# A change to a kernel

A Trainium2 kernel in raw Bass. Each change is traced through the code before it is run; then its result is given, and at the end why.

## The inputs

From the reference program:

~~~python
D_MODEL = 1024
BATCH = 1
SEQ = 256
DEPTH = 2
GRID_W = 64
CTX_LEN = 256
ROPE_BASE = 10000.0
EPS = 1e-6
N_MOD = 6
N_EVEN = (DEPTH + 1) // 2
N_ODD = DEPTH // 2
ATTN_BLK = 128
CONV_W = 4
CONV_PAD = (2, 1)
MLA_HEADS = 8
MLA_NOPE = 64
MLA_ROPE = 32
MLA_QK = MLA_NOPE + MLA_ROPE
MLA_V = 64
MLA_Q_RANK = 384
MLA_KV_RANK = 256
LRU_WIDTH = 512
LRU_BLOCKS = 8
LRU_BLOCK_DIM = LRU_WIDTH // LRU_BLOCKS
LRU_C = 8.0
AB_IN = MLA_Q_RANK + MLA_KV_RANK + MLA_ROPE + 2 * LRU_WIDTH
AB_OUT = MLA_HEADS * MLA_V + LRU_WIDTH
SWA_HEADS = 8
SWA_KV_HEADS = 2
SWA_HD = 64
WINDOW = 128
SSD_HEADS = 8
SSD_HD = 64
SSD_INNER = SSD_HEADS * SSD_HD
SSD_STATE = 128
SSD_GROUPS = 2
SSD_CHUNK = 128
SSD_CONV_DIM = SSD_INNER + 2 * SSD_GROUPS * SSD_STATE
CD_IN = SWA_HEADS * SWA_HD + 2 * SWA_KV_HEADS * SWA_HD + SSD_INNER + SSD_CONV_DIM + 2 * SSD_HEADS
CD_OUT = SWA_HEADS * SWA_HD + SSD_INNER
N_EXPERTS = 32
N_GROUPS = 4
EXPERTS_PER_GROUP = N_EXPERTS // N_GROUPS
TOP_K = 2
~~~

The reference program's inputs, by name, type and shape:

~~~text
x: float32 [1, 256, 1024]
c: float32 [1, 1024]
ctx: float32 [1, 256, 1024]
c_ctx: float32 [1024]
ada_w: float32 [2, 1024, 6144]
ada_b: float32 [2, 6144]
norm1_g: float32 [2, 1024]
norm2_g: float32 [2, 1024]
ab_w_in: float32 [1, 1024, 1696]
ab_w_out: float32 [1, 1024, 1024]
mla_q_norm_g: float32 [1, 384]
mla_w_q_up: float32 [1, 384, 768]
mla_kv_norm_g: float32 [1, 256]
mla_w_kv_up: float32 [1, 256, 1024]
mla_q_head_g: float32 [1, 96]
mla_k_head_g: float32 [1, 96]
lru_conv_w: float32 [1, 4, 512]
lru_conv_b: float32 [1, 512]
lru_w_a: float32 [1, 2, 8, 64, 64]
lru_b_a: float32 [1, 2, 512]
lru_w_x: float32 [1, 2, 8, 64, 64]
lru_b_x: float32 [1, 2, 512]
lru_lambda: float32 [1, 2, 512]
cd_w_in: float32 [1, 1024, 2320]
cd_w_out: float32 [1, 1024, 1024]
swa_q_head_g: float32 [1, 64]
swa_k_head_g: float32 [1, 64]
swa_sink: float32 [1, 8]
ssd_conv_w: float32 [1, 4, 1024]
ssd_conv_b: float32 [1, 1024]
ssd_a_log: float32 [1, 2, 8]
ssd_dt_bias: float32 [1, 2, 8]
ssd_d: float32 [1, 2, 8]
ssd_norm_g: float32 [1, 512]
router_w: float32 [1024, 32]
router_b: float32 [32]
moe_w_gate: float32 [2, 32, 1024, 512]
moe_w_up: float32 [2, 32, 1024, 512]
moe_w_down: float32 [2, 32, 512, 1024]
~~~

## The kernel

This version passes the check below. Parts that the changes do not touch are left out, as marked.

~~~python
import numpy as np
from contextlib import ExitStack
import concourse.bass as bass
from concourse import mybir
F32 = mybir.dt.float32
I32 = mybir.dt.int32
U32 = mybir.dt.uint32
ALU = mybir.AluOpType
ACT = mybir.ActivationFunctionType
AX = mybir.AxisListType
P = 128
D = 1024
KC = D // P
SEQ = 256
NT = 4
LT = SEQ // P
T = NT * P
NMOD = 6
EPS = 1e-6
BANK = 512
QR, KVR, RP = 384, 256, 32
NH, NOPE, QK, VD = 8, 64, 96, 64
LRU = 512
TM = QR + KVR + RP
HD = 64
KVH = 2
ST = 128
NE, NG, EPG, TOPK, DE = 32, 4, 8, 2, 512
# ... lines 29 to 31 left out
BIG = 1.0e30
BIGKEY = 1.0e4
class Chain:
    def __init__(self, engine, sem):
        self.engine, self.sem, self.n = engine, sem, 0
    def step(self, ins):
        self.n += 1
        ins.then_inc(self.sem, 1)
        self.engine.wait_ge(self.sem, self.n)
# ... lines 41 to 53 left out
class Core:
    def __init__(self, nc, ctx, ins, outs):
        self.nc, self.ctx, self.i, self.o = nc, ctx, ins, outs
        self.n_sem, self.stage_sems = 0, []
        def sb(name, n, dt=F32, rows=P):
            return ctx.enter_context(nc.sbuf_tensor("sb_" + name, [rows, n], dt))
        self.ring = [sb("ring0", 12288), sb("ring1", 12288)]
        self.x_flat = sb("x", NT * D)
        self.h_flat = sb("h", NT * D)
        self.ht_flat = sb("ht", NT * D)
        self.scr = sb("scratch", 15360)
        self.x = cut(self.x_flat, 0, NT, D)
        self.h = cut(self.h_flat, 0, NT, D)
        self.ht = cut(self.ht_flat, 0, KC, T)
        self.ident = sb("ident", P)
        self.cols_ab = sb("cols_ab", 49)
        self.cols_cd = sb("cols_cd", 44)
        self.stat = sb("stat", 184)
        self.bound = sb("bound", 2 * NE + 2, I32, 1)
        self.slot = sb("slot", 2 * NT, U32)
        self.wsel = sb("wsel", 2 * NT)
        self.ps = [ctx.enter_context(nc.psum_tensor(f"bank{b}", [P, BANK], F32)) for b in range(8)]
        self.mod = nc.dram_tensor("mod", [2, 2 * NMOD * D], F32).ap()
        self.sorted_out = nc.dram_tensor("sorted_out", [(MAXB[0] + 1) * MB, D], F32).ap()
        self.act_chain = Chain(nc.scalar, self.sem("act_chain"))
        self.dve_chain = Chain(nc.vector, self.sem("dve_chain"))
        self.pool_chain = Chain(nc.gpsimd, self.sem("pool_chain"))
        self.stage_sems = []
    def sem(self, name):
        self.n_sem += 1
        handle = self.nc.alloc_semaphore(name=f"{name}_{self.n_sem}")
        self.stage_sems.append(handle)
        return handle
    def done_semaphores(self, keep):
        done = [x for x in self.stage_sems if x not in keep]
# ... lines 89 to 92 left out
class Modulation:
    CH = NMOD * D // BANK
    Q = P // 32
    def __init__(self, c, segments, ring, tables, condk):
        self.c, self.segments = c, segments
        self.chunks = [(layer, ch) for layer, lo, hi in segments for ch in range(lo, hi)]
        self.n = len(self.chunks)
        self.ring = [cut(r, at, KC, BANK) for r, at in ring]
        self.scales = [a for a, (_, ch) in enumerate(self.chunks) if ch // 2 % 3 == 1]
        self.bias = tables[:, 0:self.n * P]
        self.gain = tables[:, self.n * P:(self.n + len(self.scales)) * P]
        self.n_loads = self.Q * (len(segments) + len(self.scales) // 2)
        self.condk = cut(condk, 0, KC, 32)
        self.silu = cut(c.stat, 160, 2, KC)
# ... lines 107 to 110 left out
        step, v = self.c.dve_chain.step, self.c.nc.vector
# ... lines 112 to 116 left out
        layer, ch = self.chunks[a]
# ... lines 118 to 133 left out
    def product(self, a, bank):
        w = self.ring[a % len(self.ring)]
        for k in range(KC):
            for q in range(self.Q):
                last = self.c.nc.tensor.matmul(self.c.ps[bank][32 * q:32 * q + 32, 0:P], self.condk[:, k, :], w[:, k, q * P:(q + 1) * P],
                                               start=k == 0, stop=k == KC - 1)
        return last
    def finish(self, a, bank, done):
        v = self.c.nc.vector
        part = self.bias[:, a * P:(a + 1) * P]
        last = v.tensor_tensor(part, self.c.ps[bank][:, 0:P], part, ALU.add)
        if a in self.scales:
            self.c.dve_chain.step(last)
            g = self.scales.index(a)
            last = v.scalar_tensor_tensor(part, part, 1.0, self.gain[:, g * P:(g + 1) * P], ALU.add, ALU.mult)
        last.then_inc(done, 1)
# ... lines 150 to 172 left out
    streams = [(c.ident[:], i["ident"]), (c.x[:, 0:LT, :], i["x"].rearrange("b (t p) d -> p (b t) d", p=P)),
               (c.x[:, LT:NT, :], i["ctx"].rearrange("b (t p) d -> p (b t) d", p=P))]
# ... lines 175 to 177 left out
    product, row_done, stored = c.sem("ada_product"), c.sem("ada_row_done"), c.sem("mod_stored")
# ... lines 179 to 183 left out
        c.sem(x) for x in ("mod_columns_in", "eps_set", "square_means", "roots_ready", "rows_scaled", "x_turned"))
# ... lines 185 to 237 left out
            def turn(s):
                for b in range(4):
                    if s == 1:
                        pe.wait_ge(row_done, b + 1)
                    elif b == 3:
                        pe.wait_ge(rows_copied, 2)
                    for t in range(s * LT, (s + 1) * LT):
                        pe.wait_ge(scaled, t + 1)
                        for k in (2 * b, 2 * b + 1):
                            last = nc.tensor.transpose(c.bank(turn_bank(s, b), 2, LT, P)[:, k % 2, t % LT, :], c.h[:, t, k::KC], c.ident[:])
                    last.then_inc(turned, 1)
# ... lines 249 to 285 left out
def mod_row(c, stream, layer, slot, n=1):
    at = (layer * NMOD + slot) * D
    return c.mod[stream, at:at + n * D].partition_broadcast(P)
# ... lines 289 to 293 left out
    nc, step = c.nc, c.dve_chain.step
# ... lines 295 to 297 left out
    nc, step = c.nc, c.dve_chain.step
# ... lines 299 to 311 left out
def conv_channels(c, dst, src, m, w_cols, b_col, width, streams=2):
    nc, step = c.nc, c.dve_chain.step
    out, src = dst[:, m, :].rearrange("p (s t) -> p s t", s=2)[:, 0:streams], src[:, m, 0:streams]
# ... lines 315 to 322 left out
    nc, step = c.nc, c.dve_chain.step
# ... lines 324 to 331 left out
    nc, step = c.nc, c.dve_chain.step
# ... lines 333 to 346 left out
        self.gr = cut(c.scr, 4768, 4, T)
        self.wq = cut(c.scr, 6816, QR // P, NH * QK)
        self.wkv = cut(c.scr, 9120, KVR // P, NH * (NOPE + VD))
        self.kt = cut(c.scr, 11168, NH, T)
# ... lines 351 to 358 left out
        self.sp = [c.scr[:, 15272 + 8 * j:15280 + 8 * j] for j in range(3)]
        self.qt = cut(c.ht_flat, 0, NH, T)
        self.wo = cut(c.ring[1], 0, KC, D)
# ... lines 362 to 369 left out
        self.attn_t = cut(c.scr, 6816, 4, T)
        self.p = cut(c.scr, 2688, 4, T)
        self.pt = cut(c.h_flat, 2048, 4, 4, P)
CHUNKS_AB = [(TM, LRU), (0, QR), (TM + LRU, LRU), (QR, KVR + RP)]
def project_lru_stage(c, m, w_in):
    nc, i = c.nc, c.i
    S = c.sem
    cb = c.cols_ab
    NB = 4
    units = [(0, j, m.xrp[:, j, :, 2:2 + SEQ]) for j in range(4)]
# ... lines 380 to 383 left out
    product, out_a, out_v = S("proj_product"), S("proj_copied_act"), S("proj_copied_dve")
# ... lines 385 to 388 left out
        S(x) for x in ("log_a_ready", "tanh_ready", "a_ready", "root_in_ready", "root_ready", "lru_gate_gelu"))
# ... lines 390 to 394 left out
    def source(u):
        dst = units[u][2]
        src = c.ps[u % NB][:, 0:int(np.prod(dst.shape[1:]))]
        return src.rearrange("p (a b) -> p a b", b=dst.shape[2]) if len(dst.shape) == 3 else src
    with nc.Block() as block:
        @block.sync
        def _(sp):
            sp.wait_ge(zeroed, 1)
            for d in range(2):
                for g, name in enumerate(("lru_w_a", "lru_w_x")):
                    for half in range(2):
                        src = i[name][0, d].rearrange("(j two) r q -> two r j q", two=2)[half]
# ... lines 407 to 417 left out
        def _(pe):
            def project(u):
                ch, idx, _ = units[u]
                if idx == 0:
                    pe.wait_ge(w_in[ch % 3], 16 * (ch // 3 + 1))
                if u >= NB:
                    copied(pe, u - NB)
                w = cut(c.ring[1], (ch % 3) * KC * BANK, KC, CHUNKS_AB[ch][1])
                for k in range(KC):
                    if ch % 2:
                        lhs, rhs = c.ht[:, k, idx * P:(idx + 1) * P], w[:, k, :]
                    else:
                        lhs, rhs = w[:, k, idx * P:(idx + 1) * P], c.ht[:, k, :]
                    last = nc.tensor.matmul(c.ps[u % NB][:, 0:rhs.shape[1]], lhs, rhs, start=k == 0, stop=k == KC - 1)
                last.then_inc(product, 1)
# ... lines 433 to 479 left out
        def _(dve):
# ... lines 481 to 495 left out
            def scan(d):
# ... lines 497 to 499 left out
                turn = slice(None, None, -1) if d else slice(None)
                for stream in (1, 0):
                    cols = slice(stream * SEQ, (stream + 1) * SEQ)
# ... lines 503 to 540 left out
def mla_stage(c, m, md):
    nc, i = c.nc, c.i
    S = c.sem
    lat_sum, lat_mean, lat_root, lat_norm, lat_turned, cq_t, ckv_t = (
        S(x) for x in ("latent_sums", "latent_mean", "latent_root", "latent_normed", "latent_turned", "cq_turned_copied", "ckv_turned_copied"))
    up, up_out, mean_r, root_r, head_ready, head_turned, head_copied = (
        S(x) for x in ("up_product", "up_copied", "head_mean", "head_root", "head_ready", "head_turned", "head_t_copied"))
# ... lines 548 to 550 left out
    ada_product, ada_done, stored = S("ada_product"), S("ada_row_done"), S("mod_stored")
    lat = c.stat[:, 0:8]
    ss = c.stat[:, 8:16]
    rows = [w.rearrange("p (h f) -> p h f", h=NH) for w in m.work]
# ... lines 555 to 561 left out
    with nc.Block() as block:
# ... lines 563 to 580 left out
        def _(pe):
# ... lines 582 to 594 left out
            def project(n):
                t = n % NT
                if n >= 2:
                    pe.wait_ge(up_out, n - 1)
                for q, b in enumerate(up_banks(n)):
                    if n < NT:
                        for k in range(QR // P):
                            last = nc.tensor.matmul(c.ps[b][:, 0:4 * QK], m.cqt[:, k, t * P:(t + 1) * P],
                                                    m.wq[:, k, q * 4 * QK:(q + 1) * 4 * QK], start=k == 0, stop=k == QR // P - 1)
                    else:
                        for k in range(KVR // P):
                            last = nc.tensor.matmul(c.ps[b][:], m.ckvt[:, k, t * P:(t + 1) * P],
                                                    m.wkv[:, k, q * BANK:(q + 1) * BANK], start=k == 0, stop=k == KVR // P - 1)
                last.then_inc(up, 1)
# ... lines 609 to 611 left out
            for n in range(N):
                for a in ada_chunks(n):
                    pe.wait_ge(ada_in[a % R], 16 * (a // R + 1))
                    if a >= 2:
                        pe.wait_ge(ada_done, a - 1)
                    md.product(a, 2 + a % 2).then_inc(ada_product, 1)
# ... lines 618 to 626 left out
        def _(act):
# ... lines 628 to 631 left out
            act.sem_inc(lat_sum, 1)
# ... lines 633 to 637 left out
            def copy_up(n):
# ... lines 639 to 642 left out
                for q, b in enumerate(up_banks(n)):
                    if n < NT:
                        last = nc.scalar.activation(m.work[n % 2][:, q * 4 * QK:(q + 1) * 4 * QK], c.ps[b][:, 0:4 * QK], ACT.Copy)
                    else:
                        src = c.bank(b, 4, NOPE + VD)
# ... lines 648 to 651 left out
                act.sem_inc(up_out, 1)
# ... lines 653 to 658 left out
            for n in range(N):
                t = n % NT
                act.wait_ge(head_turned, n + 1)
                dst_t = m.qt if n < NT else m.kt
# ... lines 663 to 665 left out
                act.sem_inc(head_copied, 1)
# ... lines 667 to 671 left out
        def _(dve):
# ... lines 673 to 676 left out
            dve.sem_inc(lat_mean, 1)
# ... lines 678 to 688 left out
            for n in range(N):
# ... lines 690 to 692 left out
                if n >= NT:
                    step(v.tensor_copy(w3[:, :, NOPE:], m.tm[:, t, QR + KVR:TM].unsqueeze(1).to_broadcast([P, NH, RP])))
                head_norm(c, w3, m.qg if n < NT else m.kg, sq3, ss, NH, QK, mean_r, root_r, n)
                if t < LT:
                    t1, t2 = (m.sq[:, j * 128:(j + 1) * 128].rearrange("p (h a f) -> p h a f", h=NH, a=2) for j in range(2))
                    rope(c, w3[:, :, NOPE:], m.rope[:, 0, t], m.rope[:, 1, t], t1, t2, NH, RP // 4)
                dve.sem_inc(head_ready, 1)
# ... lines 700 to 706 stand in the diff
    scored, masked, nmax_r, exp_r, p_ready, turned, pt_ready, product, out_r = (
        c.sem(x) for x in ("scored", "masked", "negative_max", "exp_done", "probs_ready", "probs_turned", "probs_t_copied", "pv_product", "attn_copied"))
# ... lines 709 to 724 stand in the diff
                        sp.wait_ge(tables_in, 16 * md.n_loads)
                    md.load_weights(sp, a, ada_in[a])
            if sp_work:
                sp_work(sp)
            if md:
                R = len(md.ring)
                for a in range(R, md.n):
                    sp.wait_ge(ada_product, a - R + 1)
                    md.load_weights(sp, a, ada_in[a % R])
                sp.wait_ge(ada_done, md.n)
# ... lines 735 to 743 left out
        def _(pe):
# ... lines 745 to 750 left out
            def turn(u):
                pe.wait_ge(p_ready, u + 1)
                if u >= 2:
                    pe.wait_ge(pt_ready, u - 1)
                for k in keys(u):
                    last = nc.tensor.transpose(c.bank(4 + u % 2, 4, P)[:, k, :], p[:, u % 4, k * P:(k + 1) * P], c.ident[:])
                last.then_inc(turned, 1)
            def values(j):
                pe.wait_ge(pt_ready, 2 * j + 2)
                if j:
                    pe.wait_ge(out_r, j)
                for k in keys(2 * j):
                    for half in range(2):
                        u = 2 * j + half
                        last = nc.tensor.matmul(c.ps[6][half * 64:half * 64 + 64, 0:P], v_of(units[u][0], k), pt[:, u % 4, k, :],
                                                start=k == units[u][2], stop=k == NT - 1)
                last.then_inc(product, 1)
            score(0)
            score(1)
            for j in range(pairs):
# ... lines 771 to 788 stand in the diff
            def exponential(u):
                h, t, k0 = units[u]
# ... lines 791 to 796 left out
                if sink is not None:
                    nc.scalar.activation(es[s], nm[s], ACT.Exp, bias=sink[:, h:h + 1]).then_inc(den_r, 1)
            exponential(0)
            exponential(1)
            for u in range(n):
                act.wait_ge(turned, u + 1)
                if u >= 4:
                    act.wait_ge(product, u // 2 - 1)
                k0 = units[u][2]
                nc.scalar.activation(pt[:, u % 4, k0:NT, :], c.bank(4 + u % 2, 4, P)[:, k0:NT, :], ACT.Copy).then_inc(pt_ready, 1)
# ... lines 807 to 809 left out
        def _(dve):
            step = c.dve_chain.step
            def maximum(u):
# ... lines 813 to 829 left out
                dve.sem_inc(nmax_r, 1)
            def copy_out(j):
                h, t, _ = units[2 * j]
                dve.wait_ge(product, j + 1)
                nc.vector.tensor_copy(dst_t[:, h // 2, t * P:(t + 1) * P], c.ps[6][:, 0:P]).then_inc(out_r, 1)
# ... lines 835 to 838 left out
            for u in range(n):
# ... lines 840 to 848 left out
                    maximum(u + 2)
# ... lines 850 to 863 stand in the diff
        self.nt = nt = NT if layer == 0 else LT
        self.small_in = c.sem("router_in")
        self.rows_in = c.sem("mod_rows_in")
        self.gu_in = [c.sem(f"gate_up_in{j}") for j in range(RING)]
        self.down_in = [c.sem(f"down_in{j}") for j in range(RING)]
        self.semaphores = [self.small_in, self.rows_in, *self.gu_in, *self.down_in]
# ... lines 870 to 875 left out
        self.before = cut(c.scr, 320, 2, P)
        o = 576
        n = NT * NE
        self.sc, self.bi, self.oh0, self.oh1, self.oh, self.rank, self.tmp = (cut(c.scr, o + j * n, NT, NE) for j in range(7))
# ... lines 880 to 883 left out
        self.which = c.scr[:, o + 192:o + 224].bitcast(U32).rearrange("p (t e) -> p t e", e=8)
# ... lines 885 to 891 left out
        self.key, self.place, self.back, self.ahead = (c.scr[:, 2064 + 32 * j:2096 + 32 * j] for j in range(4))
        self.sums = cut(c.scr, 2192, 3, NE)
        self.prior, self.spare = c.scr[:, 1960:1992], c.scr[:, 1992:2024]
# ... lines 895 to 900 left out
        self.pairs = cut(c.scr, 2448, 2, nt, NE)
        self.over = cut(c.scr, 2448, NE, nt * P // MB)
        self.rows = [cut(c.scr, 15360 - 2 * D * (nt // LT - s), 2, D) for s in range(nt // LT)]
# ... lines 904 to 910 left out
        self.yb = [c.scr[j * MB:(j + 1) * MB, 1216:1216 + D] for j in range(YB)]
        tails = [flat[:, 2 * D + k * D:2 * D + (k + 1) * D] for flat in (c.x_flat, c.h_flat) for k in range(2)]
        places = [[c.ht_flat[:, k * D:(k + 1) * D] for k in range(DE // P)], tails]
        self.spare_down = {RING + a: (place, c.sem(f"spare_down_in{a}")) for a, place in enumerate(places[:1 + layer])}
# ... lines 915 to 924 stand in the diff
        S(x) for x in ("part_logits", "part_copied", "router_logits", "router_scores", "experts_chosen", "ranks", "ident_stacked"))
    compared, load_ranks, placed, sums_ready = (S(x) for x in ("loads_compared", "load_ranks", "experts_placed", "places_summed"))
    streams = range(nt // LT)
# ... lines 928 to 951 stand in the diff
            load_matrix(c, m, sp, 2, 2, "moe_w_up")
            sp.wait_ge(h_ready, nt)
            load_matrix(c, m, sp, 2, 2, "moe_w_down")
            sp.wait_ge(part_logits, len(streams))
            load_spare_down(c, m, sp, RING)
        if pool_work:
            @block.gpsimd
            def _(pool):
                pool_work(pool)
# ... lines 961 to 967 stand in the diff
            def evict(s, banks):
                for b in banks:
                    act.wait_ge(turned, 4 * s + b + 1)
                    for k in (2 * b, 2 * b + 1):
                        last = nc.scalar.activation(c.ht[:, k, s * W:(s + 1) * W], c.bank(4 + b, 2, W)[:, k % 2, :], ACT.Identity,
                                                    bias=m.modcol[:, s, 0, k:k + 1], scale=m.modcol[:, s, 1, k:k + 1])
                    last.then_inc(ht_ready, 1)
            act.wait_ge(eps_set, 1)
            act.wait_ge(cols_in, 16 * len(streams))
# ... lines 977 to 981 left out
            for s in streams:
                act.wait_ge(part_logits, s + 1)
                nc.scalar.activation(m.part[:, s * W:(s + 1) * W], c.ps[3 * s][:, 0:W], ACT.Copy).then_inc(part_copied, 1)
            act.wait_ge(logits, 1)
# ... lines 986 to 999 stand in the diff
                for b in range(4):
                    if s > 0 and t % LT == 0:
                        pe.wait_ge(ht_ready, 4 * (s - 1) + b + 1)
                    for k in (2 * b, 2 * b + 1):
                        last = nc.tensor.transpose(c.bank(4 + b, 2, LT, P)[:, k % 2, t % LT, :], c.h[:, t, k::KC], c.ident[:])
                    if t % LT == LT - 1:
                        last.then_inc(turned, 1)
            def part_product(s):
                if s == last_stream:
                    pe.wait_ge(ht_ready, 4 * s + 2)
# ... lines 1010 to 1031 stand in the diff
                pe.wait_ge(part_copied, s + 1)
                for t in range(s * LT, (s + 1) * LT):
# ... lines 1034 to 1043 left out
            nc.tensor.matmul(c.ps[4][:, 0:NE], m.before[0:NE, 1, :], m.ahead[0:NE, :], start=True, stop=True)
            nc.tensor.matmul(c.ps[5][0:NE, 0:1], m.ahead[0:NE, :], m.before[0:NE, 1, 0:1], start=True, stop=True).then_inc(load_ranks, 1)
            pe.wait_ge(placed, 1)
            nc.tensor.matmul(c.bank(6, 3, NE), m.before[0:NE, 1, :], m.sums[0:NE, :, :], start=True, stop=True).then_inc(sums_ready, 1)
# ... lines 1048 to 1060 stand in the diff
                v.tensor_scalar(c.h[:, t, :], c.x[:, t, :], ss[:, t:t + 1], None, ALU.mult).then_inc(scaled, 1)
            def rows(t):
                g = m.rows[t // LT]
                dve.wait_ge(turned, 4 * (t // LT) + 4)
                step(v.tensor_tensor(c.h[:, t, :], c.h[:, t, :], g[:, 1, :], ALU.mult))
                v.tensor_tensor(c.h[:, t, :], c.h[:, t, :], g[:, 0, :], ALU.add).then_inc(h_ready, 1)
# ... lines 1067 to 1077 left out
                go(v.memset(m.prior[:, e:e + 1], key))
            wait()
# ... lines 1080 to 1096 stand in the diff
                for k in (2 * b, 2 * b + 1):
                    last = v.tensor_scalar(c.ht[:, k, last_stream * W:nt * P], c.bank(4 + b, 2, W)[:, k % 2, :],
                                           m.modcol[:, last_stream, 1, k:k + 1], m.modcol[:, last_stream, 0, k:k + 1], ALU.mult, ALU.add)
                last.then_inc(ht_odd, 1)
            dve.wait_ge(m.rows_in, 16 * len(streams))
# ... lines 1102 to 1147 left out
            v.tensor_scalar(m.ahead[0:NE, :], m.key[0:NE, :], m.key_col[0:NE], None, ALU.is_lt).then_inc(compared, 1)
# ... lines 1149 to 1169 left out
def load_matrix(c, m, sp, e, j, name):
    at = slice(e, e + 1) if isinstance(e, int) else bass.ds(e, 1)
    if name == "moe_w_down":
        dst, src, done = m.down[j], c.i[name].rearrange("l e (p k) n -> l p e (k n)", k=DE // P), m.down_in[j]
    else:
        dst, src, done = m.gu[j][:, int(name == "moe_w_up")], c.i[name].rearrange("l e (p k) n -> l p e (k n)", k=KC), m.gu_in[j]
    sp.dma_start(dst.rearrange("p k n -> p (k n)"), src[m.layer][:, at, :].rearrange("p e n -> p (e n)")).then_inc(done, 16)
def load_spare_down(c, m, sp, e):
    src = c.i["moe_w_down"].rearrange("l e (p k) n -> l e p (k n)", k=DE // P)[m.layer, e]
    place, done = m.spare_down[e]
    for half in range(2):
# ... lines 1181 to 1185 left out
        sp.dma_start(dst, src[:, lo * D:hi * D]).then_inc(done, 16)
# ... lines 1187 to 1192 left out
def load_rows(c, m, sp):
    for s in range(m.nt // LT):
        sp.dma_start(m.rows[s].rearrange("p a b -> p (a b)"), mod_row(c, s, m.layer, 3, 2)).then_inc(m.rows_in, 16)
# ... lines 1196 to 1200 left out
def experts_stage(c, m, used=()):
    nc, nt = c.nc, m.nt
    S = c.sem
    gathered, xt_ready, gu_product, silu_r, hm_ready, hmt_ready, y_product, y_copied = (
        S(x) for x in ("rows_gathered", "rows_turned", "gate_up_product", "silu_ready", "hidden_ready", "hidden_turned",
                       "down_product", "block_out_copied"))
# ... lines 1207 to 1213 left out
    def bound(engine, e, low, high):
        at = slice(e, e + 1) if isinstance(e, int) else bass.ds(e, 1)
# ... lines 1216 to 1343 left out
def combine_stage(c, m, layer, tiles, out=None):
    nc = c.nc
    gate_in, gathered, added = c.sem("moe_gate_in"), [c.sem(f"rows_gathered{t}") for t in tiles], c.sem("rows_added")
    stored = c.sem("out_stored")
    streams = sorted({t // LT for t in tiles})
# ... lines 1349 to 1376 left out
def combine_norm_stage(c, m, tiles, prefetch):
    nc = c.nc
    S = c.sem
    streams = sorted({t // LT for t in tiles})
# ... lines 1381 to 1383 left out
    gate_in, gathered, weighed, added = S("moe_gate_in"), [S(f"rows_gathered{t}") for t in tiles], S("first_rows_weighed"), S("rows_added")
    cols_in, eps_set, means, roots, scaled, turned, act_evicted, dve_evicted = (
        S(x) for x in ("mod_columns_in", "eps_set", "square_means", "roots_ready", "rows_scaled", "x_turned", "ht_even", "ht_odd"))
    with nc.Block() as block:
# ... lines 1388 to 1439 left out
        def _(dve):
            step, v = c.dve_chain.step, nc.vector
            def add(t):
                dve.wait_ge(weighed, t + 1)
                y0, y1 = m.pair[:, t, 0, :], m.pair[:, t, 1, :]
                step(v.scalar_tensor_tensor(y0, y1, c.wsel[:, NT + t:NT + t + 1], y0, ALU.mult, ALU.add))
                step(v.tensor_tensor(y0, y0, m.gate[:, t // LT, :], ALU.mult))
                v.tensor_tensor(c.x[:, t, :], c.x[:, t, :], y0, ALU.add).then_inc(added, 1)
            def scale(s):
                of_stream = ss[:, s * LT:(s + 1) * LT]
                dve.wait_ge(roots, s + 1)
                step(v.reciprocal(of_stream, of_stream))
                for t in range(s * LT, (s + 1) * LT):
                    v.tensor_scalar(c.h[:, t, :], c.x[:, t, :], ss[:, t:t + 1], None, ALU.mult).then_inc(scaled, 1)
# ... lines 1454 to 1493 left out
        self.qt = cut(c.scr, 7360, NH, SEQ)
        self.kt = cut(c.scr, 9408, KVH, T)
        self.y_t = cut(c.scr, 10432, 4, SEQ)
# ... lines 1497 to 1504 left out
        self.sink = c.scr[:, o + 256:o + 264]
# ... lines 1506 to 1511 left out
        self.sp = [cut(c.scr, o + 128 + 64 * j, NT, 2 * SH) for j in range(3)]
        self.far = cut(c.scr, o + 320, LT, P)
# ... lines 1514 to 1520 left out
        self.wo = cut(c.ring[1], 0, KC, D)
        self.p = cut(c.ring[1], 8192, 4, T)
        self.pt = cut(c.ring[1], 10240, 4, 4, P)
        self.attn_t = cut(c.ht_flat, 0, 4, SEQ)
# ... lines 1525 to 1528 left out
    src, at = c.i["cd_w_in"].rearrange("o (p k) n -> p (o k) n", k=KC), 0
    for c0, cols in CHUNKS_CD[ch]:
        sp.dma_start(w[:, :, at:at + cols], src[:, :, c0:c0 + cols]).then_inc(w_in[ch % 3], 16)
        at += cols
def project_ssd_stage(c, m, w_in, used):
    nc, i = c.nc, c.i
    S = c.sem
    QUERY, XBC, GATE = 4, 6, 14
    units = [(0, t) for t in range(NT)] + [(1, t) for t in range(LT)] + [(2 + j // 4, j) for j in range(8)] + [(4, j) for j in range(4)]
    weights_in = [32, 16, 16, 48, 32]
    steps_in, side = S("ssd_steps_in"), S("cd_small_in")
    product, out_v, out_a, pads = S("proj_product"), S("proj_copied_dve"), S("proj_copied_act"), S("pads_zeroed")
    conv_r, u_ready, dt_e, dt_exp, a_exp, a_ready = S("conv_ready"), S("u_ready"), S("dt_ready"), S("dt_exp"), S("a_exp"), S("a_ready")
    xs_turned, xs_copied, cum_r, gram, gram_out, row_r, e_in, e_exp, m_ready, y_part, y_done = (
        S(x) for x in ("xs_turned", "xs_copied", "cumulated", "cb_product", "cb_masked", "row_broadcast", "exponent_ready", "decay_ready",
                       "mixer_ready", "pair_done", "y_done"))
# ... lines 1545 to 1548 left out
        S(x) for x in ("head_mean", "head_root", "head_ready", "head_turned", "head_t_copied", "queries_copied"))
# ... lines 1550 to 1574 left out
    with nc.Block() as block:
        @block.sync
        def _(sp):
            sp.dma_start(m.bias, i["ssd_dt_bias"].rearrange("o d h -> o (d h)")[0].partition_broadcast(P)).then_inc(steps_in, 16)
            sp.dma_start(m.alog, i["ssd_a_log"].rearrange("o d h -> o (d h)")[0].partition_broadcast(P)).then_inc(steps_in, 16)
            loads = [(m.tri, i["tri"].rearrange("p (a b) -> p a b", a=4)), (m.far, i["far"].rearrange("p (a b) -> p a b", a=2)),
# ... lines 1581 to 1598 left out
        def _(pe):
            def project(u):
                ch, idx = units[u]
                if u == 0 or units[u - 1][0] != ch:
                    pe.wait_ge(w_in[ch % 3], weights_in[ch])
                w = cut(c.ring[1], (ch % 3) * KC * BANK, KC, sum(cols for _, cols in CHUNKS_CD[ch]))
                for k in range(KC):
                    if ch in (2, 3):
                        lhs, rhs = w[:, k, idx % 4 * P:(idx % 4 + 1) * P], c.ht[:, k, 0:wide(idx) * SEQ]
                    elif ch == 4:
                        lhs, rhs = w[:, k, idx * P:(idx + 1) * P], c.ht[:, k, 0:SEQ]
                    else:
                        lhs, rhs = c.ht[:, k, idx * P:(idx + 1) * P], w[:, k, :]
                    last = nc.tensor.matmul(c.ps[bank_of(u)][:, 0:rhs.shape[1]], lhs, rhs, start=k == 0, stop=k == KC - 1)
                last.then_inc(product, 1)
# ... lines 1614 to 1710 left out
        def _(act):
# ... lines 1712 to 1742 left out
            def copy_heads(b):
                act.wait_ge(head_turned, b + 1)
                src = c.bank(5, 4, P)[0:HD]
                if b < 2:
                    dst = m.kt[0:HD, :, 2 * b * P:(2 * b + 2) * P].rearrange("p h (t n) -> p t h n", t=2)
                    src = src.rearrange("p (t h) n -> p t h n", t=2)
# ... lines 1749 to 1766 left out
        def _(dve):
# ... lines 1768 to 1786 left out
            pairs = m.d2[:, 0, :].rearrange("p (j half) -> p half j", half=2)
# ... lines 1788 to 1805 left out
            def norm_keys():
# ... lines 1807 to 1814 left out
                dve.sem_inc(head_ready, 1)
# ... lines 1816 to 1818 left out
            def turn_queries(t):
                turn_pairs(q_rows[:, t * NH:(t + 1) * NH], t, NH)
                dve.sem_inc(head_ready, 1)
            between = (square_queries, None, norm_keys, scale_queries, lambda: turn_queries(0), lambda: turn_queries(1), None, None)
            square_keys()
            for j in range(8):
                dve.wait_ge(out_a, j + 1)
                conv_channels(c, m.u, m.xbp, j, [c.cols_cd[:, 8 * w + j:8 * w + j + 1] for w in range(4)], c.cols_cd[:, 32 + j:33 + j], 4, wide(j))
                dve.sem_inc(conv_r, 1)
# ... lines 1828 to 1838 left out
            for i_g, g in enumerate((1, 0)):
# ... lines 1840 to 1844 left out
                c.dve_chain.wait()
                dve.sem_inc(gram_out, 1)
            def exponent(n):
# ... lines 1848 to 1850 left out
                for s in lat_tiles:
                    at = slice(s * P, (s + 1) * P)
                    v.tensor_scalar(m.e[n % 6][:, s, at], c.ps[1 + n % 4][:, at], m.kb[:, s, column(n):column(n) + 1], 0.0, ALU.add, ALU.min
                                    ).then_inc(e_in, 1)
            def finish(j):
                dve.wait_ge(y_part, 2 * j + 2)
                step(v.scalar_tensor_tensor(m.y[:, j, :], m.u[:, j, 0:SEQ], m.d_col[:, j:j + 1], c.bank(6 + j % 2, 2, SEQ)[:, j // 2, :],
                                            ALU.mult, ALU.add))
                dve.wait_ge(out_a, 8 + j + 1)
                v.tensor_tensor(m.y[:, j, :], m.y[:, j, :], m.z[:, j, :], ALU.mult).then_inc(y_done, 1)
# ... lines 1861 to 1877 left out
            c.dve_chain.wait()
def program(nc, ins, outs):
    with ExitStack() as ctx:
# ... lines 1881 to 1885 left out
        last = Modulation(c, [(1, 6, Modulation.CH)], [(c.ring[0], j * KC * BANK) for j in range(3)],
                          c.ring[1][:, 8192:9216], c.ring[1][:, 9216:10240])
        everyone = range(NT)
        mo = MoE(c, 0)
        m = MixerAB(c)
        w_in = [c.sem(f"ab_w_in{j}") for j in range(3)]
# ... lines 1892 to 1899 left out
        wo_in, zeros, cleared = c.sem("ab_wo_in"), c.sem("zeros_ready"), c.sem("spare_blocks_cleared")
        def loads(sp):
            sp.dma_start(m.wo, ins["ab_w_out"].rearrange("o (k p) n -> p (o k) n", p=P)).then_inc(wo_in, 16)
        def clear_spare_blocks(pool):
            none, rows = c.scr[:, 3584:3584 + D], c.sorted_out.shape[0]
            nc.gpsimd.memset(none, 0.0).then_inc(zeros, 1)
            pool.wait_ge(zeros, 1)
            parts = range(NE * MB, rows, P)
            for r in parts:
# ... lines 1909 to 1917 stand in the diff
            load_matrix(c, mo, sp, 1, 1, "moe_w_down")
# ... lines 1919 to 1925 stand in the diff
            for ch in range(3):
                load_cd_chunk(c, sp, w_in, ch)
        combine_norm_stage(c, mo, everyone, first_chunks)
        mo = MoE(c, 1)
        m = MixerCD(c)
        project_ssd_stage(c, m, w_in, c.done_semaphores([*w_in, *mo.semaphores]))
        wo_in = c.sem("cd_wo_in")
        def loads(sp):
            sp.dma_start(m.wo, ins["cd_w_out"].rearrange("o (k p) n -> p (o k) n", p=P)).then_inc(wo_in, 16)
            load_expert(c, mo, sp, 0, 0)
# ... lines 1936 to 1949 stand in the diff
          "mla_w_q_up", "mla_kv_norm_g", "mla_w_kv_up", "mla_q_head_g", "mla_k_head_g", "lru_conv_w", "lru_conv_b",
          "lru_w_a", "lru_b_a", "lru_w_x", "lru_b_x", "lru_lambda", "cd_w_in", "cd_w_out", "swa_q_head_g",
          "swa_k_head_g", "swa_sink", "ssd_conv_w", "ssd_conv_b", "ssd_a_log", "ssd_dt_bias", "ssd_d", "ssd_norm_g",
          "router_w", "router_b", "moe_w_gate", "moe_w_up", "moe_w_down"]
def shape_constants():
# ... lines 1955 to 1967 left out
    far = np.stack([np.where(a[None, :] <= a[:, None], 0, -BIG),
# ... lines 1969 to 1974 left out
def kernel(**inputs):
# ... lines 1976 to 1980 left out
    ins = {k[3:]: nc.dram_tensor(k, v.shape, mybir.dt.from_np(v.dtype), kind="ExternalInput").ap() for k, v in arrays.items()}
    outs = {"out": nc.dram_tensor("out_latents", [1, SEQ, D], F32, kind="ExternalOutput").ap()}
    program(nc, ins, outs)
    return run_bass_kernel_spmd(nc, [arrays], core_ids=[0]).results[0]["out_latents"]
~~~

## The check

Each version is built for the chip and then run in the instruction-level simulator with its race detector on. The run must end, and the outputs must be finite and agree with the reference within bounds. A version can fail by a data race, a semaphore race, a deadlock, NaN or inf, wrong values, a read of memory that it has not written, or a refusal by the build. The simulator fills memory that was never written with NaN and refuses most reads of bytes that still belong to an earlier tile.

## Change 1, to the kernel above

~~~diff
--- before.py
+++ after.py
@@ -700,7 +700,7 @@
                 for a in ada_chunks(n):
                     dve.wait_ge(ada_product, a + 1)
                     md.finish(a, 2 + a % 2, ada_done)
-def attention_stage(c, units, qt, kt, v_of, scale, dst_t, p, pt, width, sink=None, mask=None, sp_work=None, md=None):
+def attention_stage(c, units, qt, kt, v_of, scale, dst_t, p, pt, width, sink=None, mask=None, sp_work=None, md=None, out=None):
     nc = c.nc
     n = len(units)
     pairs = n // 2
@@ -709,16 +709,20 @@
     den_r = c.sem("sink_exp")
     ada_after = {}
     if md:
-        ada_after = {3 + a * (pairs - 6) // (md.n - 1): a for a in range(md.n)}
+        ada_after = dict(zip((3, 4, 5, 8, 9, 12), range(md.n)))
         ada_in = [c.sem(f"ada_w_in{j}") for j in range(len(md.ring))]
         ada_product, ada_done, stored, preset, tables_in, columns = (
             c.sem(x) for x in ("ada_product", "ada_row_done", "mod_stored", "mod_tables_preset", "mod_tables_in", "cond_columns"))
     nm, rs, es = ([c.stat[:, a + s:a + s + 1] for s in range(4)] for a in (0, 4, 8))
+    out_gate_in, out_product, out_added = (c.sem(x) for x in ("out_gate_in", "out_product", "out_added"))
+    by_tile = NH // 2
+    out_after = {by_tile * (u // 2 + 1) + 2 + u % 2: u for u in range(out.ahead)}
     def keys(u):
         return range(units[u][2], NT)
     with nc.Block() as block:
         @block.sync
         def _(sp):
+            out.load_gates(sp, out_gate_in)
             if md:
                 for a in range(len(md.ring)):
                     if a == 1:
@@ -771,18 +775,29 @@
                 for u in (2 * j + 2, 2 * j + 3):
                     if u < n:
                         score(u)
-                turn(2 * j)
-                turn(2 * j + 1)
-                if j:
-                    values(j - 1)
+                if j in out_after:
+                    u = out_after[j]
+                    pe.wait_ge(out.wo_in, 16)
+                    pe.wait_ge(out_r, by_tile * (u // 2 + 1))
+                    if u:
+                        pe.wait_ge(out_added, u)
+                    if md:
+                        pe.wait_ge(ada_done, len([b for b in ada_after if b < j]))
+                    out.product(u, 7).then_inc(out_product, 1)
                 if j in ada_after:
                     a = ada_after[j]
+                    if out_after and j > min(out_after):
+                        pe.wait_ge(out_added, len([b for b in out_after if b < j]))
                     if a == 0:
                         pe.wait_ge(columns, 1)
                     else:
                         pe.wait_ge(ada_done, a)
                     pe.wait_ge(ada_in[a % len(md.ring)], 16 * (a // len(md.ring) + 1))
                     md.product(a, 7).then_inc(ada_product, 1)
+                turn(2 * j)
+                turn(2 * j + 1)
+                if j:
+                    values(j - 1)
             values(pairs - 1)
         @block.scalar
         def _(act):
@@ -850,14 +865,41 @@
                 j = u // 2
                 if u % 2 and j:
                     copy_out(j - 1)
-                    if j - 1 in ada_after:
-                        if ada_after[j - 1] == 0:
+                    if j in ada_after:
+                        if ada_after[j] == 0:
                             dve.wait_ge(tables_in, 16 * md.n_loads)
-                        dve.wait_ge(ada_product, ada_after[j - 1] + 1)
-                        md.finish(ada_after[j - 1], 7, ada_done)
+                        dve.wait_ge(ada_product, ada_after[j] + 1)
+                        md.finish(ada_after[j], 7, ada_done)
+                    if j in out_after:
+                        if out_after[j] == 0:
+                            dve.wait_ge(out_gate_in, 16 * len(out.streams))
+                        dve.wait_ge(out_product, out_after[j] + 1)
+                        out.add(out_after[j], 7, out.tmps[0]).then_inc(out_added, 1)
             copy_out(pairs - 1)
 RING = 3
 YB = 4
+class Output:
+    def __init__(self, c, layer, tiles, wo, halves, gates_at, tmps_at, wo_in):
+        self.c, self.layer, self.wo, self.halves, self.wo_in = c, layer, wo, halves, wo_in
+        self.units = [(t, q) for t in tiles for q in range(2)]
+        self.ahead = 2 * (len(tiles) - 1)
+        self.streams = sorted({t // LT for t in tiles})
+        self.gates = [c.scr[:, gates_at + s * D:gates_at + (s + 1) * D] for s in self.streams]
+        self.tmps = [c.scr[:, at:at + BANK] for at in tmps_at]
+    def load_gates(self, engine, done):
+        for s in self.streams:
+            engine.dma_start(self.gates[s], mod_row(self.c, s, self.layer, 2)).then_inc(done, 16)
+    def product(self, u, bank):
+        t, q = self.units[u]
+        for k in range(KC):
+            src = self.halves[k // 4][:, k % 4, t * P:(t + 1) * P]
+            last = self.c.nc.tensor.matmul(self.c.ps[bank][:], src, self.wo[:, k, q * BANK:(q + 1) * BANK], start=k == 0, stop=k == KC - 1)
+        return last
+    def add(self, u, bank, tmp):
+        (t, q), c, v = self.units[u], self.c, self.c.nc.vector
+        cols = slice(q * BANK, (q + 1) * BANK)
+        c.dve_chain.step(v.tensor_tensor(tmp, c.ps[bank][:], self.gates[t // LT][:, cols], ALU.mult))
+        return v.tensor_tensor(c.x[:, t, cols], c.x[:, t, cols], tmp, ALU.add)
 class MoE:
     def __init__(self, c, layer):
         self.layer = layer
@@ -915,10 +957,10 @@
         self.semaphores += [done for _, done in self.spare_down.values()]
         self.pair = cut(c.scr, 4096, NT, 2, D)
         self.gate = cut(c.scr, 0, 2, D)
-def output_front_stage(c, m, tiles, wo, halves, gates_at, tmp_at, sp_work, pool_work=None, pool_done=None):
+def output_front_stage(c, m, tiles, out, sp_work, pool_work=None, pool_done=None):
     nc, nt = c.nc, m.nt
     S = c.sem
-    gate_in, product, taken = S("out_gate_in"), S("out_product"), S("out_added")
+    product, taken = S("out_product"), S("out_added")
     cols_in, eps_set, means, roots, scaled, turned, ht_ready, ht_odd, h_ready = (
         S(x) for x in ("mod_columns_in", "eps_set", "square_means", "roots_ready", "rows_scaled", "x_turned", "ht_ready", "ht_odd", "h_ready"))
     part_logits, part_copied, logits, scored, chosen, ranked, stacked = (
@@ -928,24 +970,20 @@
     last_stream = nt // LT - 1
     ss = c.stat[:, 0:NT]
     W = LT * P
-    gates = [c.scr[:, gates_at + s * D:gates_at + (s + 1) * D] for s in streams]
-    tmp = c.scr[:, tmp_at:tmp_at + BANK]
-    units = [(t, q) for t in tiles for q in range(2)]
+    last_tile = nt - 1
     def spread(ap, n):
         return ap.unsqueeze(len(ap.shape)).to_broadcast([*ap.shape, n])
     with nc.Block() as block:
         @block.sync
         def _(sp):
-            for s in streams:
-                sp.dma_start(gates[s], mod_row(c, s, m.layer, 2)).then_inc(gate_in, 16)
             at = (m.layer * NMOD + 3) * D
             for s in streams:
                 sp.dma_start(m.modcol[:, s], c.mod[s, at:at + 2 * D].rearrange("(a p k) -> p a k", a=2, k=KC)).then_inc(cols_in, 16)
             load_router(c, m, sp)
             sp_work(sp)
-            sp.wait_ge(product, len(units))
+            sp.wait_ge(product, 2)
             load_gate_up(c, m, sp, 1, 1)
-            sp.wait_ge(taken, len(units))
+            sp.wait_ge(taken, 2)
             if m.layer == 0:
                 pool_done(sp)
                 load_matrix(c, m, sp, 2, 2, "moe_w_gate")
@@ -961,7 +999,8 @@
         @block.scalar
         def _(act):
             def root(t):
-                act.wait_ge(taken, 2 * t + 2)
+                if t == last_tile:
+                    act.wait_ge(taken, 2)
                 nc.scalar.activation(c.h[:, t, :], c.x[:, t, :], ACT.Square, scale=D ** -0.5, accum_out=ss[:, t:t + 1]).then_inc(means, 1)
                 act.wait_ge(means, t + 1)
                 nc.scalar.activation(ss[:, t:t + 1], ss[:, t:t + 1], ACT.Sqrt, bias=m.eps).then_inc(roots, 1)
@@ -986,14 +1025,6 @@
             nc.scalar.activation(m.sc[:, 0:nt, :], c.bank(1, 16, NE)[:, 0:nt, :], ACT.Sigmoid).then_inc(scored, 1)
         @block.tensor
         def _(pe):
-            def project(u):
-                t, q = units[u]
-                if u >= 4:
-                    pe.wait_ge(taken, u - 3)
-                for k in range(KC):
-                    src = halves[k // 4][:, k % 4, t * P:(t + 1) * P]
-                    last = nc.tensor.matmul(c.ps[u % 4][:], src, wo[:, k, q * BANK:(q + 1) * BANK], start=k == 0, stop=k == KC - 1)
-                last.then_inc(product, 1)
             def turn(t):
                 s = t // LT
                 pe.wait_ge(scaled, t + 1)
@@ -1010,22 +1041,23 @@
                     pe.wait_ge(ht_odd, 2)
                 else:
                     pe.wait_ge(ht_ready, 4 * s + 4)
-                pe.wait_ge(taken, len(units) if s else 2 * nt - 3)
                 for i in range(KC // CB):
                     for q in range(CB):
                         k = q * (KC // CB) + i
                         last = nc.tensor.matmul(c.ps[3 * s][MB * q:MB * q + MB, 0:W], m.rw[:, k, :], c.ht[:, k, s * W:(s + 1) * W],
                                                 start=i == 0, stop=i == KC // CB - 1)
                 last.then_inc(part_logits, 1)
-            for t in tiles:
-                project(2 * t)
-                project(2 * t + 1)
-                if t:
-                    turn(t - 1)
+            out.product(out.ahead, 1).then_inc(product, 1)
+            for t in range(min(LT, last_tile)):
+                turn(t)
+            out.product(out.ahead + 1, 2).then_inc(product, 1)
+            for t in range(LT, last_tile):
+                turn(t)
             pe.wait_ge(m.small_in, 64)
             for s in range(last_stream):
                 part_product(s)
-            turn(nt - 1)
+            turn(last_tile)
+            pe.wait_ge(taken, 2)
             part_product(last_stream)
             pe.wait_ge(stacked, 1)
             for s in streams:
@@ -1048,13 +1080,6 @@
         @block.vector
         def _(dve):
             step, go, wait, v = c.dve_chain.step, c.dve_chain.go, c.dve_chain.wait, nc.vector
-            def add(u):
-                t, q = units[u]
-                dve.wait_ge(product, u + 1)
-                cols = slice(q * BANK, (q + 1) * BANK)
-                step(v.tensor_tensor(tmp, c.ps[u % 4][:], gates[t // LT][:, cols], ALU.mult))
-                step(v.tensor_tensor(c.x[:, t, cols], c.x[:, t, cols], tmp, ALU.add))
-                dve.sem_inc(taken, 1)
             def scale(t):
                 dve.wait_ge(roots, t + 1)
                 step(v.reciprocal(ss[:, t:t + 1], ss[:, t:t + 1]))
@@ -1080,17 +1105,21 @@
             for row, col in ((m.prior, m.prior_col), (m.count, m.e_col)):
                 step(v.tensor_tensor(m.spare[0:NE, :], row[0:NE, :], c.ident[0:NE, 0:NE], ALU.mult))
                 step(v.tensor_reduce(col[0:NE], m.spare[0:NE, :], AX.X, ALU.add))
-            dve.wait_ge(gate_in, 16 * len(streams))
-            for t in tiles:
-                add(2 * t)
-                if t:
-                    scale(t - 1)
-                if t == NT - 1:
-                    dve.wait_ge(m.rows_in, 16 * len(streams))
-                    rows(0)
-                    rows(1)
-                add(2 * t + 1)
-            scale(nt - 1)
+            def add(q):
+                dve.wait_ge(product, q + 1)
+                out.add(out.ahead + q, 1 + q, out.tmps[1]).then_inc(taken, 1)
+            for t in range(min(LT, last_tile)):
+                scale(t)
+            add(0)
+            for t in range(LT, last_tile):
+                scale(t)
+            if last_tile >= LT:
+                dve.wait_ge(m.rows_in, 16 * len(streams))
+                rows(0)
+                rows(1)
+            dve.wait_ge(taken, 1)
+            add(1)
+            scale(last_tile)
             dve.wait_ge(cols_in, 16 * len(streams))
             for b in (1, 3):
                 dve.wait_ge(turned, 4 * last_stream + b + 1)
@@ -1909,9 +1938,10 @@
                 n = min(P, rows - r)
                 pool.dma_start(c.sorted_out[r:r + n, :], none[0:n, :]).then_inc(cleared, 16)
             pool.wait_ge(cleared, 16 * len(parts))
+        out = Output(c, 0, everyone, m.wo, (m.attn_t, m.gr), 9216, (0, 3072), wo_in)
         units = [(h, t, 0 if t < LT else LT) for t in everyone for h in range(NH)]
         attention_stage(c, units, m.qt, lambda h: m.kt[:, h, :], lambda h, k: m.v[:, k, h * VD:(h + 1) * VD],
-                        QK ** -0.5, m.attn_t, m.p, m.pt, QK, sp_work=loads, md=last)
+                        QK ** -0.5, m.attn_t, m.p, m.pt, QK, sp_work=loads, md=last, out=out)
         def first_weights(sp):
             load_rows(c, mo, sp)
             load_expert(c, mo, sp, 0, 0)
@@ -1919,7 +1949,7 @@
         def blocks_cleared(sp):
             sp.wait_ge(cleared, 16 * len(range(NE * MB, c.sorted_out.shape[0], P)))
         used = c.done_semaphores([*mo.semaphores, wo_in, zeros, cleared])
-        output_front_stage(c, mo, everyone, m.wo, (m.attn_t, m.gr), 9216, 3072, first_weights, clear_spare_blocks, blocks_cleared)
+        output_front_stage(c, mo, everyone, out, first_weights, clear_spare_blocks, blocks_cleared)
         experts_stage(c, mo, used)
         w_in = [c.sem(f"cd_w_in{j}") for j in range(3)]
         def first_chunks(sp):
@@ -1936,14 +1966,15 @@
             load_matrix(c, mo, sp, 2, 2, "moe_w_gate")
             load_spare_down(c, mo, sp, RING + 1)
             sp.wait_ge(wo_in, 16)
+        out = Output(c, 1, range(LT), m.wo, (m.attn_t, m.y_t), 11456, (12480, 8192), wo_in)
         units = [(h, t, 0) for t in range(LT) for h in range(NH)]
         attention_stage(c, units, m.qt, lambda h: m.kt[:, h // (NH // KVH), :],
                         lambda h, k: m.kv[:, k, KVH * HD + h // (NH // KVH) * HD:KVH * HD + (h // (NH // KVH) + 1) * HD],
-                        HD ** -0.5, m.attn_t, m.p, m.pt, HD, sink=m.sink, mask=lambda t: (1 - t, m.far[:, t, :]), sp_work=loads)
+                        HD ** -0.5, m.attn_t, m.p, m.pt, HD, sink=m.sink, mask=lambda t: (1 - t, m.far[:, t, :]), sp_work=loads, out=out)
         def first_weights(sp):
             load_rows(c, mo, sp)
             load_matrix(c, mo, sp, 1, 1, "moe_w_down")
-        output_front_stage(c, mo, range(LT), m.wo, (m.attn_t, m.y_t), 9216, 8192, first_weights)
+        output_front_stage(c, mo, range(LT), out, first_weights)
         experts_stage(c, mo)
         combine_stage(c, mo, 1, range(LT), outs["out"])
 INPUTS = ["x", "c", "ctx", "c_ctx", "ada_w", "ada_b", "norm1_g", "norm2_g", "ab_w_in", "ab_w_out", "mla_q_norm_g",
~~~

### Trace

**Step 1. The hunks in order.**
- `attention_stage` gains `out`. `ada_after` becomes a fixed table, three semaphores are added, and `out_after` is built. SP first runs `out.load_gates(sp, out_gate_in)`.
- In the PE loop, `out.product(u, 7)` and `md.product(a, 7)` now come before `turn` and `values`. Both use bank 7.
- In the DVE loop, `md.finish` is keyed by `j` and `out.add` is added, with `tmps[0]`.
- New class `Output` holds gate views, temporaries, the product and the add.
- `output_front_stage` drops the gate loads and most products. It keeps two products, in banks 1 and 2, and `taken` now counts to 2.
- `program` gives layer 0 gates at 9216 and tmps (0, 3072). It gives layer 1 gates at 11456 and tmps (12480, 8192).

**Step 2. Schedule tables, layer 0.** There are 32 units, so pairs = 16 and `by_tile` = 4. `out.ahead` = 2·3 = 6. `out_after` is 6:0, 7:1, 10:2, 11:3, 14:4, 15:5. `md.n` is 6 (chunks 6 to 11), so `ada_after` is 3:0, 4:1, 5:2, 8:3, 9:4, 12:5. The keys are disjoint and all lie below 16.

**Step 3. Can the PE and DVE waits lock?** At j=6 PE waits `out_r` ≥ 4. `copy_out(3)` runs in DVE iteration 4, and `values(3)` was issued in PE iteration 4. PE also waits `ada_done` ≥ 3, set in DVE iteration 5. At j=7 it waits `out_added` ≥ 1, which follows `copy_out(5)` in DVE iteration 6, fed by `values(5)` from PE iteration 6. At j=8 it waits `out_added` ≥ 2 and `ada_done` ≥ 3. At j=10 it waits `out_r` ≥ 8 (`copy_out(7)`, DVE iteration 8), `out_added` ≥ 2 and `ada_done` ≥ 5. At j=12 it waits `out_added` ≥ 4. At j=15 it waits `out_added` ≥ 5 and `ada_done` ≥ 6. Each count comes from an earlier DVE iteration, and on DVE each wait of iteration j needs a product that PE issues earlier in iteration j than `values(j - 1)`. No cycle shows in the printed lines.

**Step 4. Bank 7.** Do two products overlap in it, or does one overwrite before a read? Every out product waits for all earlier adds and all earlier `ada_done`. Every ada product waits for earlier out adds through `if out_after and j > min(out_after)`, and for a=1 to 5 also for `ada_done` ≥ a. Writer and reader of bank 7 alternate under semaphores.

**Step 5. The attention operand.** `out.product(0, 7)` reads `attn_t[:, k % 4, 0:128]`, written by `copy_out(0..3)`. `out_r` ≥ 4 covers those four increments, and later `copy_out` calls write other column blocks. `wo_in` ≥ 16 covers `m.wo` in ring[1] 0 to 8192. The modulation tables sit from 8192 upward, so they do not meet it.

**Step 6. Where do the gates land, and when?** The load has moved from the front stage to the start of the attention block. Views for layer 0: `self.gates = [c.scr[:, gates_at + s * D:...] for s in self.streams]`, with `gates_at` = 9216, D = 1024, and streams [0, 1] because tiles are 0 to 3. Gate 0 covers 9216 to 10240. Gate 1 covers 10240 to 11264, on all 128 partitions through `partition_broadcast(P)`.

The `MixerAB` layout in `scr` is:
- `gr` at 4768, 4·512 = 2048, ends 6816.
- `wq` at 6816, 3·768 = 2304, ends 9120.
- `wkv` at 9120, 2·1024 = 2048, ends 11168.
- `kt` at 11168, 8·512 = 4096, ends 15264.

Each of the first three ends exactly where the next begins, so the reading of `cut` as an offset plus a dense shape is consistent. `wkv` is a projection weight used by `mla_stage`, so its space is dead in attention. `kt` is not dead.

**Step 7. Overlap.** Gate 1 reaches 11264 and `kt` begins at 11168. The 96 columns 11168 to 11263 are `kt[:, 0, 0:96]`, the keys of head 0 for the first 96 positions. Attention uses `lambda h: m.kt[:, h, :]` for scoring.

**Step 8. Are those columns read in this stage?** Unit 0 is (h=0, t=0, k0=0), and unit 8 is (h=0, t=1, k0=0). Both score against keys from block 0, which includes columns 0 to 95. Units 16 and 24 have k0 = 2 and start at column 256. So two units read the overlapped bytes. The body of `score` is left out, but its key operand is handed in as `m.kt` and its range is given by `keys(u)`.

**Step 9. Does anything order the DMA against those reads?** SP issues `load_gates` as its first instructions, with no wait before them. The only printed wait on `out_gate_in` is on DVE at j=6, `dve.wait_ge(out_gate_in, 16 * len(out.streams))`. That waits for the gates' arrival before the add and does not hold the DMA until PE has read `kt`. PE starts with `score(0)` and has no wait on the gate load. The Trainium skill's overview says engines run in parallel and meet only through semaphores, so the DMA write and the PE read of the same SBUF bytes are unordered. In the old code this load stood in the next stage's block, after every score.

The values would be spoiled too: unit 8 is scored at j=3, and by then mod-row numbers may stand in place of its keys. That follows from the same race.

**Step 10. Remaining places.** Layer 1: gates are 11456 to 12480, directly after `y_t` (10432 + 4·256 = 11456), and `tmps[0]` is 12480 to 12992. The base `o` of `sink` and `far` is left out, so overlap there cannot be judged. `tmps[0]` of layer 0 is 0 to 512; what lies there is unprinted. `tmps[1]` = 3072 lies in `m.p` (2688 to 4736), but is used only in the front stage.

Front stage: products 6 and 7 go to banks 1 and 2, transposes to banks 4 to 7, and partial logits to banks 0 and 3. `root(last_tile)` waits `taken` ≥ 2. `add(1)` waits `taken` ≥ 1 before reusing the temporary. Layer 1 gives `ahead` = 2, `out_after` 6:0 and 7:1, with 8 pairs, which fits.

**Step 11. Weighing.** The schedule, counters and banks hold where printed. The fault that stands is the layer-0 gate row written over the first 96 columns of `kt` while PE scores them. It depends on no input, and the absence of ordering is present on every schedule, so the race detector should meet it first. Wrong scores would come only after it. The forecast is a data race in the first attention stage.

Verdict before the run: it fails with a data race (chance of passing: 4 in 100).

### Result

The version failed with a data race.

~~~text
RaceCondition: Single-core race (core 0)
WRITE(sb_scratch) without proper synchronization with prior op READ(sb_scratch) which is PE instruction #879, but this WRITE is only synchronized with PE instructions through #878. The current op is SDMA packets on HWDGE queue of SP (qSPDynamicHW) engines 0,1,2,3,4,5,6,7,8,9,10,11,12,13,14,15 (#46 on engine 0).
Prior Instruction I-2004 :  PE Matmult out=[dt.float32@bank0_set:[[512, 128], [1, 512]]] in=[dt.float32@sb_scratch_set+11168:[[15360, 96], [1, 512]], dt.float32@sb_ht_set:[[4096, 96], [1, 128]]] start_tensor_calc=True stop_tensor_calc=True tile_size=(128, 128) tile_position=(0, 0)  update:S[scored_83]++1
Current Instruction I-1971 :  SP DMACopy out=[dt.float32@sb_scratch_set+10240:[[15360, 128], [1, 1024]]] in=[dt.float32@mod_set+14336:[[0, 128], [1, 1024]]] queue=qSPDynamicHW mode=Copy oob_is_err=True cce_op=AluOpType.bypass single_packet=False ant_dge_precooked=True  update:S[out_gate_in_102]+=16
  Fil
~~~

## Trying a fix

Steps 7 and 9 found it: the WRITE is layer 0's second gate row at 10240, the READ a score matmul at 11168, `kt` of head 0. A repair must end the rows by 11168; `gates_at` 9120 does, exactly, inside dead `wkv` and above `attn_t`, which ends at 8864.

~~~diff
--- before.py
+++ after.py
@@ -1939,5 +1939,5 @@
                 pool.dma_start(c.sorted_out[r:r + n, :], none[0:n, :]).then_inc(cleared, 16)
             pool.wait_ge(cleared, 16 * len(parts))
-        out = Output(c, 0, everyone, m.wo, (m.attn_t, m.gr), 9216, (0, 3072), wo_in)
+        out = Output(c, 0, everyone, m.wo, (m.attn_t, m.gr), 9120, (0, 3072), wo_in)
         units = [(h, t, 0 if t < LT else LT) for t in everyone for h in range(NH)]
         attention_stage(c, units, m.qt, lambda h: m.kt[:, h, :], lambda h, k: m.v[:, k, h * VD:(h + 1) * VD],
~~~

The two rows now cover 9120 to 11168, so they meet neither `kt` nor `attn_t`, and the front stage's `m.rows` start at 11264. The 96 newly used columns belong to `wkv`, though a left-out view could lie there. The larger risk is a second fault behind the first: columns 0 to 512 in layer 0, or layer 1's 11456 to 12992, whose neighbours rest on left-out offsets. A pass is likelier than not. Chance of passing: 75 in 100.

The patched version passed the check.

The pass confirms that gate rows at 9120 to 11168 clear the race; the patched version was not run on a chip. The patch cures the fault and keeps the early load. "A repair must end the rows by 11168" is too strong: SP could instead wait for unit 8's score before loading the second row, which delays that load. The forecast's remarks on left-out views were guesses; the check met no fault there.

## Why change 1 failed

The deciding rule is the Trainium skill's overview: engines run in parallel and meet only through semaphores. DVE's wait on `out_gate_in` orders the gate data for the add, but nothing before the load. Before the change, the stage boundary protected these lines: the same address was loaded in the next block, after scoring. A chip would probably be harmed too, as unit 8 reads the same columns at j=3, well after the load is issued; this is inferred.

The trace in hindsight. The forecast was right, and steps 6 to 9 decided it: the layout sum, the 96-column overlap, the two reading units and the missing order. Recounted, these hold: 11264 − 11168 = 96, units 0 and 8 begin at key block 0, unit 8 is scored at j=3.

Steps 8 and 9 rested on the left-out body of `score` and the left-out start of the PE block; the message's matmul confirms the read and the missing order. Step 3 is too wide where it says that on DVE each wait of iteration j needs a product issued earlier than `values(j - 1)`: `copy_out(j - 1)` waits for `values(j - 1)` itself, and the waits on `tables_in` and `out_gate_in` need DMAs. Its finding of no cycle stands, as the patched run ended. Step 10 left open what lies at scratch 0 to 512 and layer 1's `o`. The patched version keeps both places, and the simulator accepted them.

To carry over. When a load moves into an earlier stage, at its old scratch address or a new one, add up its full extent, every stream's row included, against what is still live there, and look for a wait before the write; a wait before the loaded data is used does not protect the bytes it overwrites.
